# Two-layer trunk: attention with pooling, then state space with convolution

A Trainium2 kernel in Tile, and a series of changes to it. Each change is traced through the code, then its result is given.

The kernel runs a 512 by 1024 input through two layers: the first gates causal attention and running means, the second a chunked state-space scan and a 31-tap depthwise convolution. The projections in `proj_t`, `proj_cols` and `out_mm` stream weight blocks through `wblock`, split both operands into high and low float32r parts and issue three matmuls per product into PSUM banks. Side work is registered in the `after` lists and traced by `run_after` behind a named weight block, so these lists set the code order. In layer two, `su_turn` regroups a projection into `Ut[m]`, `s5_state` and `s5_out` compute block `m` and send it through DRAM into `yb[m]`, and `s5_yT` splits that with a ScalarE copy and a GpSimd subtract. Dependences between tile accesses order the engines, and a slot passes on only when every access to the old tile is done.

## The inputs

The reference program's inputs, by name, type and shape:

~~~text
x: float32 [1, 512, 1024]
pre_norm_g: float32 [2, 1024]
post_norm_g: float32 [2, 1024]
e_w_in: float32 [1, 1024, 3072]
e_pool_w: float32 [1, 4, 128, 128]
e_pool_scale: float32 [1, 512]
e_w_out: float32 [1, 1024, 1024]
o_w_in: float32 [1, 1024, 2560]
o_lam_re: float32 [1, 32, 64]
o_lam_im: float32 [1, 32, 64]
o_log_dt: float32 [1, 32]
o_b_re: float32 [1, 32, 64, 16]
o_b_im: float32 [1, 32, 64, 16]
o_c_re: float32 [1, 32, 16, 64]
o_c_im: float32 [1, 32, 16, 64]
o_d: float32 [1, 512]
o_glu_w: float32 [1, 512, 1024]
o_glu_b: float32 [1, 1024]
o_dw: float32 [1, 31, 512]
o_ln_g: float32 [1, 512]
o_ln_b: float32 [1, 512]
o_pw: float32 [1, 512, 512]
o_w_out: float32 [1, 1024, 1024]
~~~

## The kernel

This version passes the check below. Parts that the changes do not touch are left out, as marked.

~~~python
from collections import defaultdict
from contextlib import ExitStack, nullcontext
import math
import numpy as _np
import concourse.bacc as bacc
import concourse.bass as bass
import concourse.tile as tile
from concourse import mybir
from concourse._compat import with_exitstack
from concourse.bass_utils import run_bass_kernel_spmd
from concourse.masks import make_identity
F32 = mybir.dt.float32
F32R = mybir.dt.float32r
BF16 = mybir.dt.bfloat16
I32 = mybir.dt.int32
AF = mybir.ActivationFunctionType
ALU = mybir.AluOpType
AX = mybir.AxisListType
PSUM = bass.MemoryType.PSUM
DRAM = bass.MemoryType.DRAM
MUL, ADD, SUB, MAX, MIN = ALU.mult, ALU.add, ALU.subtract, ALU.max, ALU.min
T, D = 512, 1024
EPS = 1e-6
Q = 4
NCH = T // Q
NG, NS, NI = 32, 64, 16
GC = 8
NSET = NG // GC
KC = 31
WARM = 3
RND = 12582912.0
@with_exitstack
def tile_hybrid_trunk(ctx, tc, A):
    nc = tc.nc
    x, out = A["x"], A["out"]
    V, S, G = nc.vector, nc.scalar, nc.gpsimd
    const = ctx.enter_context(tc.tile_pool(name="const", bufs=1))
    hp = ctx.enter_context(tc.tile_pool(name="hp", bufs=2))
    xv = ctx.enter_context(tc.tile_pool(name="xv", bufs=8))
    wp = ctx.enter_context(tc.tile_pool(name="wp", bufs=4))
    sm = ctx.enter_context(tc.tile_pool(name="sm", bufs=8))
    pz = ctx.enter_context(tc.tile_pool(name="pz", bufs=4, space=PSUM))
    pt = ctx.enter_context(tc.tile_pool(name="pt", bufs=2, space=PSUM))
    dr = ctx.enter_context(tc.tile_pool(name="dr", bufs=8, space=DRAM))
    def f(ap):
        return ap.bitcast(F32)
    def tt(e, o, a, b, op):
        return e.tensor_tensor(o, a, b, op=op)
    def stt(e, o, a, s, b, op0, op1):
        e.scalar_tensor_tensor(o, a, s, b, op0=op0, op1=op1)
    def ts(e, o, a, s1, s2, op0, op1=None):
        if op1 is None:
            e.tensor_scalar(o, a, s1, None, op0=op0)
        else:
            e.tensor_scalar(o, a, s1, s2, op0=op0, op1=op1)
    def tcol(t):
        return slice(t * 128, (t + 1) * 128)
# ... lines 58 to 61 left out
    def rsqrt(v, n=1, t=None, seed=None):
        y = sm.tile([128, n], F32, tag=f"rsy{n}", name="rsy")
        if t is None:
            t = sm.tile([128, n], F32, tag=f"rst{n}", name="rst")
# ... lines 66 to 74 left out
    def root(v, bias, n=1):
        q, w, r = (sm.tile([128, n], F32, tag=f"{a}{n}", name=a) for a in ("rq", "rw", "rr"))
        S.activation(q, v, AF.Sqrt, bias=bias)
        ts(V, w, v, bias, -0.5, ADD, MUL)
        V.reciprocal(r, q)
        if n == 1:
            ts(V, q, r, w, r, MUL, MUL)
            ts(V, r, q, 1.5, r, ADD, MUL)
        else:
            stt(V, q, r, w, r, MUL, MUL)
            stt(V, r, q, 1.5, r, ADD, MUL)
        return r
    def mm3(p, sh, sl, mh, ml, start, stop):
        nc.tensor.matmul(p, sh, mh, start=start, stop=False)
        nc.tensor.matmul(p, sh, ml, start=False, stop=False)
        return nc.tensor.matmul(p, sl, mh, start=False, stop=stop)
    def split(hi, lo, src, eng=None):
        i = S.activation(hi, src, AF.Copy)
        tt(eng or V, lo, src, f(hi), SUB)
        return i
# ... lines 95 to 97 left out
    def wp_block():
        hi = wp.tile([128, 2, 512], F32R, tag="whi", name="whi")
        lo = wp.tile([128, 2, 512], F32R, tag="wlo", name="wlo")
        return hi, lo
    def add_group(name, ap, kord, segs, eng, gain=None, alloc=wp_block, by_input=False, by_output=False, j0=0):
        for j, k2 in enumerate(kord):
            index[name, j0 + j] = len(order)
            order.append((ap, k2, segs, eng, gain, alloc, by_input, by_output))
    def load(upto, parts=((0, 2),)):
        while loaded[0] < min(upto, len(order)):
            ap, k2, segs, *_, by_output = order[loaded[0]]
            b = Block()
            b.raw = wp.tile([128, 2, 512], F32, tag="raw", name="raw", bufs=3)
# ... lines 111 to 131 left out
    def prefetch(upto):
        while emitted[0] < min(upto, len(order)):
# ... lines 134 to 138 left out
            if gain is None and not by_input and not isinstance(hi, list):
                with tc.issue_after(hold[i]) if i in hold else nullcontext():
                    S.activation(hi, b.raw, AF.Copy)
                tt(eng, lo, b.raw, f(hi), SUB)
            for h in range(2):
# ... lines 144 to 147 left out
                elif isinstance(hi, list):
                    with tc.issue_after(hold[i]) if i in hold else nullcontext():
                        S.activation(hi[h], b.raw[:, h], AF.Copy)
                    tt(eng, lo[h], b.raw[:, h], f(hi[h]), SUB)
# ... lines 152 to 160 left out
    def wblock(name, j, ahead=3):
        i = index[name, j]
        prefetch(i + 1 + ahead)
        return blocks[i]
    after, last_mm = defaultdict(list), [None]
    def run_after(*key):
        for fn in after.pop(key, []):
            fn()
    def zbanks():
        return [pz.tile([128, 512], F32, tag="z", name="z") for _ in range(4)]
    def proj_t(name, sh, sl):
        z = zbanks()
        for j in range(4):
            w = wblock(name, j)
            for t in range(4):
                for i in range(2):
                    k = j * 2 + i
                    last_mm[0] = mm3(z[t], sh[k][:, tcol(t)], sl[k][:, tcol(t)], w.h[i], w.l[i], k == 0, k == 7).ins
            run_after(name, j)
        return z
    def proj_c(name, sh, sl, nk=8):
        z = zbanks()
        for j in range(nk // 2):
            proj_cols(z, name, j, 3, sh, sl, slice(0, T), nk)
            run_after(name, j)
        return z
    def proj_cols(z, name, j, ahead, sh, sl, hc, nk=8, ms=range(4)):
        w = wblock(name, j, ahead)
        for m in ms:
            for i in range(2):
                k = j * 2 + i
                b = mm3(z[m][:, hc], w.h[i][:, tcol(m)], w.l[i][:, tcol(m)], sh[k][:, hc], sl[k][:, hc],
                        k == 0, k == nk - 1)
        last_mm[0] = b.ins
    warm = const.tile([128, 1], F32, name="warm")
    V.memset(warm, 0.0)
    S.activation(warm, warm, AF.Square)
    ident = const.tile([128, 128], F32, name="ident")
    make_identity(nc, ident)
    l0 = ExitStack()
    ps = l0.enter_context(tc.tile_pool(name="ps", bufs=2, space=PSUM))
    wk = l0.enter_context(tc.tile_pool(name="wk", bufs=2))
    qp = l0.enter_context(tc.tile_pool(name="qp", bufs=5))
    l0p = {"pk": l0.enter_context(tc.tile_pool(name="pk", bufs=1))}
    pstk = ExitStack()
    pe = pstk.enter_context(tc.tile_pool(name="pe", bufs=1))
    def big():
        return qp.tile([128, 4, 512], F32, tag="qk", name="qk")
    def bigr():
        return qp.tile([128, 4, 512], F32R, tag="qk", name="qk")
    xa, xb = big(), big()
    xs0 = [(xx[:, 2 * i], xx[:, 2 * i + 1]) for xx in (xa, xb) for i in range(2)]
    def load_x(xs, t, hs=(0, 1)):
        for h in hs:
            nc.sync.dma_start(xs[h], x[0, tcol(t), h * 512:(h + 1) * 512])
    gcol = const.tile([128, 8], F32, name="gcol")
    gn = pe.tile([8, 128], F32, name="gn")
# ... lines 218 to 226 left out
    add_group("o00", A["e_w_out"][0], OK0, [(0, 512)], G)
    add_group("o01", A["e_w_out"][0], OK0, [(512, 512)], G, alloc=lambda: alt.pop(0)())
    alt = []
    add_group("sa", w1, K8, [(0, 256), (1024, 128), (1536, 128)], G, by_input=True)
    add_group("sb", w1, K8, [(256, 256), (1152, 128), (1664, 128)], G, by_input=True)
    add_group("ab1", w1, K8, [(1280, 256), (1792, 256)], G)
    add_group("gd", w1, K8, [(2048, 512)], G)
    add_group("gc", w1, K8, [(512, 512)], G)
    add_group("gl0", A["o_glu_w"][0], K4, [(0, 256), (512, 256)], G, by_output=True)
# ... lines 236 to 249 left out
    lamn = pe.tile([32, 2, 2, 64], F32, name="lamn")
    for i, nm in ((0, "o_lam_re"), (1, "o_lam_im")):
        nc.sync.dma_start(lamn[:, i], A[nm][0].unsqueeze(1).to_broadcast([32, 2, 64]))
    ldt = pe.tile([128, NG], F32, name="ldt")
# ... lines 254 to 256 left out
    cs = wk.tile([128, 4, 2, 32], F32, name="cs", bufs=1)
    nc.sync.dma_start(cs, A["rope"].rearrange("(t p) s c -> p t s c", p=128))
    mask = wk.tile([128, 128], F32, name="mask", bufs=1)
    nc.sync.dma_start(mask, A["mask"])
    def sumsq(src, jpool):
        ss = sm.tile([128, 1], F32, tag="ss", name="ss")
        jk = jpool.tile([128, 512], BF16, tag="junk", name="junk", bufs=1)
        S.activation(jk[:, 0:src.shape[-1]], src, AF.Square, scale=1.0 / 32.0, accum_out=ss)
        return ss
    def new_hT():
        hh = [hp.tile([128, 4, T], F32R, tag="hh", name=f"hh{k}") for k in range(2)]
        hl = [hp.tile([128, 4, T], F32R, tag="hl", name=f"hl{k}") for k in range(2)]
        return hh, hl
    def by_k(tiles):
        return [t[:, i] for t in tiles for i in range(4)]
    def to_hT(src, q, t, hh, hl):
        p = pt.tile([128, 4, 128], F32, tag="t", name="tp")
        for i in range(4):
            nc.tensor.transpose(p[:, i], src[:, tcol(i)], ident)
        return split(hh[q][:, :, tcol(t)], hl[q][:, :, tcol(t)], p)
    def wt():
        return wk.tile([128, 512], F32, tag="t", name="wt", bufs=5)
    p = pt.tile([128, 4, 128], F32, tag="t", name="tp")
    for _ in range(WARM):
        nc.tensor.matmul(p[:, 0], ident, ident, start=True, stop=True)
    p = pt.tile([128, 8], F32, tag="t", name="tp")
# ... lines 283 to 286 left out
    ssq = sm.tile([128, 2, 4], F32, tag="ssq", name="ssq", bufs=1)
    def hT0(t, qs):
        for q in qs:
            i = to_hT(xs0[t][q], q, t, *h0)
        return i.ins
    def ss0(t):
        for q in range(2):
            jk = wk.tile([128, 512], BF16, tag="junk", name="junk", bufs=1)
            S.activation(jk, xs0[t][q], AF.Square, scale=1.0 / 32.0, accum_out=ssq[:, q, t:t + 1])
    s2 = const.tile([128, 1], F32, name="s2")
    V.memset(s2[0:64], 1.0)
    V.memset(s2[64:128], -1.0)
    U = const.tile([128, 9, 2, 16], F32, name="U")
    rho = const.tile([128, NG], F32, name="rho")
    Pd, Gd = [], []
    Kd = dr.tile([NI, NG // 2, 2, Q, NI], F32, tag="kd", name="kd", bufs=1)
    par = {}
    def psm(name, n=NG):
        return pe.tile([128, n], F32, tag=name, name=name)
    def tmp():
        return pe.tile([128, NG], F32, tag="tmp", name="tmp", bufs=8)
    def e2k(tag, bufs=1):
        return pe.tile([128, 512], F32, tag=tag, name=tag, bufs=bufs)
# ... lines 310 to 357 left out
    def cmul(e, orr, oi, ar, ai, br, bi, x1, x2):
        tt(e, x1, ai, bi, MUL)
        tt(e, x2, ar, bi, MUL)
        tt(e, orr, ar, br, MUL)
        tt(e, orr, orr, x1, SUB)
        tt(e, oi, ai, br, MUL)
        tt(e, oi, oi, x2, ADD)
    DR = (slice(32, 64), slice(96, 128))
    def s5_loads():
        b1 = pe.tile([128, NG, NI], F32, name="b1")
        b2 = pe.tile([128, NG, NI], F32, name="b2")
        with nc.allow_non_contiguous_dma(reason="state-major parameters"):
            for dst, lo, nm in ((b1, 0, "o_b_re"), (b1, 64, "o_b_im"), (b2, 0, "o_b_im"), (b2, 64, "o_b_re")):
                nc.sync.dma_start(dst[lo:lo + 64], A[nm][0].rearrange("g p i -> p g i"))
        par.update(b1=b1, b2=b2)
    def s5_loads2():
        cn = e2k("e1", 2).rearrange("p (m a b) -> p m a b", m=4, a=2)
        for i, nm in ((0, "o_c_re"), (1, "o_c_im")):
            nc.sync.dma_start(cn[:, :, i], A[nm][0].rearrange("(m g) c p -> (g c) m p", m=4))
        dm = pe.tile([128, NG // 2, 2 * NI], F32, name="dm")
        for r in DR:
            nc.sync.dma_start(dm[r].rearrange("p g c -> p (g c)"), A["o_d"][0:1, :].broadcast_to([32, 512]))
        par.update(cn=cn, dm=dm)
    lam = pe.tile([128, 2, NG], F32, name="lam")
    def s5_lam():
        p = pt.tile([128, 2, NG], F32, tag="t", name="tp")
        for i in range(2):
            nc.tensor.transpose(p[:, i], lamn[:, i].rearrange("p a b -> p (a b)"), ident[0:32, 0:32])
        S.activation(lam, p, AF.Copy)
    def s5_small():
# ... lines 388 to 394 left out
        AR = pe.tile([128, Q + 1, NG], F32, name="AR")
        AI = pe.tile([128, Q + 1, NG], F32, name="AI")
# ... lines 397 to 430 left out
    def s5_bc():
        AR, AI, fr, fi = (par[n] for n in ("AR", "AI", "fr", "fi"))
        ct1 = pe.tile([128, NG, NI], F32, name="ct1")
        ct2 = pe.tile([128, NG, NI], F32, name="ct2")
        p = pt.tile([128, 512], F32, tag="t", name="tp")
        with tc.issue_after(q_end[0]):
            for m in range(4):
                nc.tensor.transpose(p[:, tcol(m)], par["cn"][:, m].rearrange("p a b -> p (a b)"), ident)
# ... lines 439 to 444 left out
        IC = pe.tile([128, 8, 128 + 2 * NI], F32, name="IC")
        G.tensor_copy(IC[:, :, 0:128], ident.unsqueeze(1).to_broadcast([128, 8, 128]))
        kk = pe.tile([128, NG // 2, 2 * NI], F32, name="kk")
        b1, b2 = par["b1"], par["b2"]
        def bc(ap):
            return ap.unsqueeze(2).to_broadcast([128, NG, NI])
# ... lines 451 to 457 left out
        GR = pe.tile([128, Q, NG], F32, name="GR")
        GI = pe.tile([128, Q, NG], F32, name="GI")
# ... lines 460 to 463 left out
    def s5_phasors():
        for k in range(9):
            uc, us = U[:, k, 0], U[:, k, 1]
            a1, a2 = (const.tile([128, 16], F32, tag=n, name=n, bufs=1) for n in ("pa1", "pa2"))
            if k:
                cmul(G, uc, us, U[:, k - 1, 0], U[:, k - 1, 1], U[:, k - 1, 0], U[:, k - 1, 1], a1, a2)
            tt(G, a1, uc, uc, MUL)
            tt(G, a2, us, us, MUL)
            tt(G, a1, a1, a2, ADD)
            ts(G, a1, a1, -0.5, 1.5, MUL, ADD)
            tt(G, uc, uc, a1, MUL)
            tt(G, us, us, a1, MUL)
    ev_, last_rope, q_end = {}, [None], [None]
    def s5_set_e(c):
# ... lines 478 to 482 left out
        with tc.issue_after(last_rope[0]) if c > 1 else nullcontext():
# ... lines 484 to 488 left out
            g1, g2 = (pe.tile([128, GC, Q, NI], F32, tag=n, name=n, bufs=b) for n, b in (("g1", 2), ("g2", 1)))
# ... lines 490 to 495 left out
        Gd.append(dr.tile([128, 512], F32, tag="gd", name="gd"))
        nc.sync.dma_start(Gd[c].rearrange("p (g q) -> p g q", g=GC), g1.rearrange("p g q i -> p g (q i)"))
    def s5_set_p(c):
# ... lines 499 to 501 left out
        for h in (0, 2):
            p = (ps if h else pt).tile([128, 2, 128 + 2 * NI], F32, tag="s" if h else "t", name="tp")
            with tc.issue_after(last_mm[0]) if c < 2 else nullcontext():
                for i in range(2):
                    nc.tensor.matmul(p[:, i], ev[:, h + i], IC[:, c % 2 * 4 + h + i], start=True, stop=True)
            S.activation(pv[:, h:h + 2], p[:, :, 0:128], AF.Copy)
            S.activation(kk[:, c * 4 + h:c * 4 + h + 2], p[:, :, 128:], AF.Copy)
        Pd.append(dr.tile([128, 512], F32, tag="pd", name="pd"))
        nc.sync.dma_start(Pd[c], pin)
        if c == NSET - 1:
            with nc.allow_non_contiguous_dma(reason="lag kernels"):
                for g, r in enumerate(DR):
                    o = slice(g * NI, g * NI + NI)
# ... lines 515 to 518 left out
    def late_loads():
        with tc.issue_after(ld_ins[0].ins):
            s5_loads()
        load(index["k", 2] + 1)
        with tc.issue_after(ld_ins[0].ins):
            s5_loads2()
    after["q", 0] += [late_loads]
    after["q", 0] += [s5_small, s5_phasors]
    after["v", 1] += [lambda: root0_row()]
    after["k", 0] += [s5_bc, lambda: s5_set_e(0)]
    after["k", 1] += [lambda: s5_set_e(1)]
    for c, key in enumerate((("v", 0), ("v", 0), ("v", 1), ("v", 2))):
        after[key] += [lambda c=c: s5_set_p(c)] + ([lambda c=c: s5_set_e(c + 2)] if c + 2 < NSET else [])
    def rope_evac(z, t):
        zv = z.rearrange("p (h d) -> p h d", h=4)
        q = wt().rearrange("p (h d) -> p h d", h=4)
        r = wk.tile([128, 4, 32], F32, tag="r", name="r")
        cosb = csr[:, t, 0].unsqueeze(1).to_broadcast([128, 4, 32])
        sinb = csr[:, t, 1].unsqueeze(1).to_broadcast([128, 4, 32])
        S.activation(q[:, :, 32:128], zv[:, :, 32:128], AF.Copy, scale=rc0[0][:, t:t + 1])
        tt(V, r[:, :, 0:16], zv[:, :, 16:32], sinb[:, :, 0:16], MUL)
        tt(V, r[:, :, 16:32], zv[:, :, 0:16], sinb[:, :, 16:32], MUL)
        tt(V, zv[:, :, 0:32], zv[:, :, 0:32], cosb, MUL)
        last_rope[0] = tt(V, q[:, :, 0:32], zv[:, :, 0:32], r, ADD).ins
        return q
    rc0 = []
    csf = cs.rearrange("p t s c -> p t (s c)")
    csr = cs
    rbc = wk.tile([128, T], F32, name="rbc", bufs=1)
    def root0():
        v = sm.tile([128, 4], F32, tag="v0", name="v0", bufs=1)
        stt(V, v, ssq[:, 0], EPS, ssq[:, 1], ADD, ADD)
        rc0.append(rsqrt(v, 4))
        tt(V, csf, csf, rc0[0].unsqueeze(2).to_broadcast([128, 4, 64]), MUL)
    def root0_row():
        p = pt.tile([128, 4, 128], F32, tag="t", name="tp")
        for t in range(4):
            nc.tensor.transpose(p[:, t], rc0[0][:, t:t + 1].to_broadcast([128, 128]), ident)
        S.activation(rbc, p.rearrange("p t n -> p (t n)"), AF.Copy)
    def q_first():
# ... lines 559 to 562 left out
        for st in steps:
# ... lines 564 to 568 left out
            elif st[0] == "x":
                with tc.issue_after(split0[2]):
                    ss0(st[1])
            elif st[0] == "h":
# ... lines 573 to 575 left out
            else:
                t, j = st
                for i in range(2):
                    k = j * 2 + i
                    last_mm[0] = mm3(z[t], h0h[k][:, tcol(t)], h0l[k][:, tcol(t)], w[j].h[i], w[j].l[i], k == 0, k == 7).ins
        q_end[0] = last_mm[0]
        return z
    qk = []
    for name, nxt in (("q", "k"), ("k", "v")):
# ... lines 585 to 588 left out
        def tr(t, qs=qs, th=th, tl=tl):
            p = pt.tile([128, 4, 128], F32, tag="t", name="tp")
            for h in range(4):
                nc.tensor.transpose(p[:, h], qs[t][:, h], ident)
            split(th[:, :, tcol(t)], tl[:, :, tcol(t)], p)
        after[nxt, 0] = [lambda tr=tr: (tr(0), tr(1))] + after[nxt, 0]
        after[nxt, 1] = [lambda tr=tr: (tr(2), tr(3))] + after[nxt, 1]
    qh, ql, kh, kl = qk
    scale = 1.0 / math.sqrt(128.0)
    Pn, Pt, vh, vl = {}, {}, [], []
    def open_l0():
        pstk.close()
        for nm in ("ph", "cp", "pu"):
            l0p[nm] = l0.enter_context(tc.tile_pool(name=nm, bufs=1))
    ATT = ((("v", 1), 0, 0), (("v", 2), 1, 0), (("v", 2), 0, 1),
           (("pg0", 0), 2, 0), (("pg0", 1), 1, 1), (("pg0", 1), 0, 2), (("pg0", 2), 2, 1), (("pg0", 3), 1, 2), (("pg0", 3), 0, 3),
           (("pg1", 0), 2, 2), (("pg1", 1), 1, 3), (("pg1", 2), 2, 3))
    def att_scores(h):
        for qi in range(4):
            nk = (qi + 1) * 128
            s = ps.tile([128, 512], F32, tag="s", name="s")
            mm3(s[:, :nk], qh[:, h, tcol(qi)], ql[:, h, tcol(qi)], kh[:, h, :nk], kl[:, h, :nk], True, True)
            tt(V, s[:, tcol(qi)], s[:, tcol(qi)], mask, ADD)
            m, nm, su, rs = (sm.tile([128, 1], F32, tag=n, name=n) for n in ("m", "nm", "su", "rs"))
            V.tensor_reduce(m, s[:, :nk], axis=AX.X, op=MAX)
            ts(V, nm, m, -scale, None, MUL)
            P = l0p["pk"].tile([128, 512], F32, tag="P", name="P", bufs=4)
# ... lines 616 to 619 left out
    def att_trans(h):
        for k in range(4):
            p = pt.tile([128, 512], F32, tag="t", name="tp")
            for qi in range(k, 4):
                nc.tensor.transpose(p[:, tcol(qi)], Pn[h, qi][:, tcol(k)], ident)
            ph = l0p["ph"].tile([128, 512 - 128 * k], F32R, tag=f"ph{k}", name="ph")
            pl = l0p["ph"].tile([128, 512 - 128 * k], F32R, tag=f"pl{k}", name="pl")
            split(ph, pl, p[:, k * 128:])
            Pt[h, k] = (ph, pl)
    att = []
    def att_pv(h):
        if not att:
            att.append(big())
        o = ps.tile([128, 512], F32, tag="s", name="o")
        for k in range(4):
            ph, pl = Pt[h, k]
            mm3(o[:, k * 128:], vh[k][:, tcol(h)], vl[k][:, tcol(h)], ph, pl, k == 0, k == 3)
        S.activation(att[0][:, h], o, AF.Copy)
    Td, tabs = dr.tile([2, 128, 16 * NCH], F32, tag="td", name="td", bufs=1), []
    def s5_tables():
        xx = l0p["cp"].tile([128, 2, 256], F32, name="xx")
        for h in range(2):
            c, s = (l0p["cp"].tile([128, 1024], F32, tag="ch", name="tab", bufs=4).rearrange("p (g c) -> p g c", c=NCH)
# ... lines 643 to 654 left out
    def tab_store(h):
        with tc.issue_after(ld_ins[0].ins):
            for i, w in enumerate(tabs[h]):
                nc.sync.dma_start(Td[i, :, h * 1024:h * 1024 + 1024], w.rearrange("p g c -> p (g c)"))
    after["v", 3] += [s5_tables]
    after["pg0", 3] += [lambda: tab_store(0)]
    after["pg1", 1] += [lambda: tab_store(1)]
    after["v", 2] += [open_l0]
    for key, fn, h in ATT:
        after[key] += [lambda fn=fn, h=h: (att_scores, att_trans, att_pv)[fn](h)]
    z = proj_t("v", h0h, h0l)
    for t in range(4):
        a = xv.tile([128, 512], F32R, tag="v", name="vh")
        b = xv.tile([128, 512], F32R, tag="v", name="vl")
# ... lines 669 to 673 left out
    pscale = const.tile([128, 4], F32, name="pscale")
    pwt = wt()
    pwh = pu.tile([128, 4, 128], F32R, name="pwh")
    pwl = pu.tile([128, 4, 128], F32R, name="pwl")
    rcnt = wk.tile([128, 4, 16], F32, name="rcnt", bufs=1)
    with nc.allow_non_contiguous_dma(reason="per-channel scales"):
        nc.sync.dma_start(pscale, A["e_pool_scale"][0].rearrange("(g p) -> p g", p=128))
    pwt = pwt.rearrange("p (g d) -> p g d", g=4)
# ... lines 682 to 686 left out
    def pool_branch(g, zg, zu):
        sgb[g] = pu.tile([128, 16 + 512], F32, tag="u", name="sgb", bufs=5)[:, 0:512]
        tt(V, sgb[g], zg, rbc, MUL)
        S.activation(sgb[g], sgb[g], AF.Silu)
        w = 2 << g
        u = pu.tile([128, 16 + 512], F32, tag="u", name="u", bufs=5)
# ... lines 693 to 696 left out
        while step < w:
            b = pu.tile([128, 16 + 512], F32, tag="u", name="ub", bufs=5)
# ... lines 699 to 706 left out
        mh = cp.tile([128, 512], F32R, tag="mh", name="mh")
        ml = cp.tile([128, 512], F32R, tag="ml", name="ml")
        split(mh, ml, m)
        ms[g] = (mh, ml)
    def pool_mm(g):
        y = ps.tile([128, 512], F32, tag="s", name="y")
        mm3(y, pwh[:, g], pwl[:, g], ms[g][0], ms[g][1], True, True)
        yc = wt()
        stt(V, yc, y, pscale[:, g:g + 1], sgb[g], MUL, MUL)
        chl = cp.tile([128, 1024], F32R, tag="ch", name="chl", bufs=4)
        ch[4 + g], cl[4 + g] = chl[:, 0:512], chl[:, 512:]
        split(ch[4 + g], cl[4 + g], yc)
    for n, nxt in ((0, "pg1"), (1, "ga")):
        z = proj_c(f"pg{n}", h0h, h0l)
        for i in range(2):
            g = 2 * n + i
            if g < 3:
                after[nxt, i] = [lambda g=g: pool_mm(g)] + after[nxt, i]
            pool_branch(g, z[i], z[2 + i])
    vec = const.tile([128, 4, 2], F32, name="vec")
    gb = const.tile([128, 8], F32, name="gb")
    dw = const.tile([128, 4, KC + 1], F32, name="dw")
    def conv_loads():
        par["dwn"] = pk.tile([128, 512], F32, tag="P", name="dwn", bufs=4)[0:KC]
        nc.sync.dma_start(par["dwn"], A["o_dw"][0])
        with nc.allow_non_contiguous_dma(reason="per-channel scales"):
            nc.sync.dma_start(vec[:, :, 0], A["o_ln_g"][0].rearrange("(m p) -> p m", p=128))
            nc.sync.dma_start(vec[:, :, 1], A["o_ln_b"][0].rearrange("(m p) -> p m", p=128))
            nc.sync.dma_start(gb, A["o_glu_b"][0].rearrange("(m p) -> p m", p=128))
    def conv_params():
        p = pt.tile([128, 4, KC + 1], F32, tag="t", name="tp")
        for m in range(4):
            nc.tensor.transpose(p[:, m, 0:KC], par["dwn"][:, tcol(m)], ident[0:KC, 0:KC])
        S.activation(dw[:, :, 0:KC], p[:, :, 0:KC], AF.Copy)
    gpost, gpre1 = [], []
    def load_gains():
        for lst, src in ((gpost, A["post_norm_g"][0:1]), (gpre1, A["pre_norm_g"][1:2])):
            for h in range(2):
                t_ = pk.tile([128, 512], F32, tag="P", name="gain", bufs=4)
                nc.sync.dma_start(t_, src[:, h * 512:(h + 1) * 512].broadcast_to([128, 512]))
                lst.append(t_)
    after["ga", 0] += [conv_loads]
    after["ga", 2] += [conv_params]
    after["ga", 2] += [load_gains]
    z = proj_c("ga", h0h, h0l)
    cah, cal = bigr(), bigr()
    for g in range(4):
        tt(V, z[g], z[g], rbc, MUL)
        if g == 1:
            pool_mm(3)
        S.activation(z[g], z[g], AF.Silu)
    for g in range(4):
        tt(V, z[g], z[g], att[0][:, g], MUL)
        ch[g], cl[g] = cah[:, g], cal[:, g]
        gated = split(ch[g], cl[g], z[g]).ins
        if g == 1:
            hold[index["o00", 3]] = gated
    for j in range(4):
        hold[index["o01", j]] = gated
    def out_mm(z, names, c, t, ch, cl, kord, ahead):
        for j, k2 in enumerate(kord):
            w = wblock(names, j, ahead(j))
            for i in range(2):
                k = k2 * 2 + i
                mm3(z, ch[k][:, tcol(t)], cl[k][:, tcol(t)], w.h[i][:, c], w.l[i][:, c],
                    j == 0 and i == 0, j == 3 and i == 1)
    alt += [lambda: (lambda a: (a[:, 0:2], a[:, 2:4]))(bigr()) for _ in range(3)]
    alt.append(lambda: [[pu.tile([128, 528], F32R, tag="u", name="ow", bufs=5)[:, 0:512] for _ in range(2)] for _ in range(2)])
    xt = [[xv.tile([128, 512], F32, tag="v", name="xh") for _ in range(2)] for _ in range(4)]
    with tc.issue_after(ld_ins[0].ins):
        for t in range(4):
            load_x(xt[t], t)
# ... lines 779 to 781 left out
    def next_hT(t, xn):
        for q in range(2):
            to_hT(xn[q], q, t, *h1)
    def root2(ss):
        se = sm.tile([128, 1], F32, tag="se", name="se")
        ts(V, se, ss[0], EPS, None, ADD)
        return root(ss[1], se)
    def add_norm(t, yg, ss):
# ... lines 790 to 796 left out
        if t == 3:
            S.activation(warm, r, AF.Sigmoid)
        xn = [wt(), wt()]
        for q in range(2):
# ... lines 801 to 803 left out
    z2 = [ps.tile([128, 512], F32, tag="s", name="z") for _ in range(2)]
# ... lines 805 to 810 left out
    for t, q in ((0, 0), (1, 0), (0, 1), (1, 1), (2, 0), (2, 1), (3, 0), (3, 1)):
        if t < 2 and not q:
            z = z2[t]
        else:
            z = (ps if t == 3 else pz).tile([128, 512], F32, tag="s" if t == 3 else "z", name="z")
            out_mm(z, f"o0{q}", full, t, ch, cl, OK0, lambda j: 3 - j)
        ss[t].append(sumsq(z, wk))
        yg[t].append(z)
# ... lines 819 to 821 left out
        if q:
            if t:
                next_hT(t - 1, xns[t - 1])
            xns.append(add_norm(t, yg[t], ss[t]))
    zb = zbanks()
    z_sa = zb[2:] + zb[:2]
    for j in range(4):
        proj_cols(z_sa, "sa", j, 3 - j, hh, hl, slice(0, 256))
# ... lines 830 to 834 left out
    pa = l1.enter_context(tc.tile_pool(name="pa", bufs=1, space=PSUM))
    ps = l1.enter_context(tc.tile_pool(name="ps1", bufs=1, space=PSUM))
    kp = l1.enter_context(tc.tile_pool(name="kp", bufs=4))
    sp = l1s.enter_context(tc.tile_pool(name="sp", bufs=1))
    sc = l1s.enter_context(tc.tile_pool(name="sc", bufs=2))
    def lt():
        return kp.tile([128, 512], F32, tag="lt", name="lt", bufs=4)
    ones = kp.tile([128, 128], F32, name="ones", bufs=1)
    V.memset(ones, 1.0 / 512.0)
    tb = sp.tile([128, NG // 2, 128], F32, name="tb")
    def toeplitz():
        G.memset(tb, 0.0)
        for g in range(2):
            for j in range(Q):
                i0 = (g * Q + j) * NI
                nc.sync.dma_start(tb[i0:i0 + NI, :, i0:g * 64 + 64], Kd[:, :, g, 0:Q - j].rearrange("i r q o -> i r (q o)"))
    sets, Ut, yb, yT = {}, {}, {}, [None] * 4
    def s5_load(m):
        p = sc.tile([128, 4, 128], F32, tag="p", name="pin", bufs=1)
        g = sc.tile([128, 8, 64], F32, tag="g", name="gout", bufs=1)
        nc.sync.dma_start(p.rearrange("p r n -> p (r n)"), Pd[m])
        nc.sync.dma_start(g.rearrange("p g n -> p (g n)"), Gd[m])
        rot = []
        for d in range(2):
            w = sc.tile([128, 8, NCH], F32, tag=f"rot{d}", name="rot", bufs=2)
            for h in range(2):
                nc.sync.dma_start(w[h * 64:h * 64 + 64].rearrange("p g c -> p (g c)"),
                                  Td[d, m // 2 * 64:m // 2 * 64 + 64, m % 2 * 8 * NCH:(m % 2 + 1) * 8 * NCH])
            rot.append(w)
        sets[m] = [p, g, None, rot]
    def su_turn(m, z):
        us = kp.tile([128, Q, NCH], F32, tag="yl", name="us")
        S.activation(us, z.rearrange("p (c j) -> p j c", j=Q), AF.Copy)
        ud = dr.tile([Q, 128, NCH], F32, tag="ud", name="ud", bufs=4)
        nc.sync.dma_start(ud.rearrange("j p c -> p j c"), us)
        Ut[m] = kp.tile([128, 4, NCH], F32, tag="yh", name="ug")
        for g in range(2):
            nc.sync.dma_start(Ut[m][g * 64:g * 64 + 64], ud.rearrange("j (i r g) c -> g (j i) r c", r=4, g=2)[g])
    def s5_state(m):
        sets[m][2] = []
        both = [pt.tile([128, 4, NCH], F32, tag="t", name="s") for _ in range(2)]
# ... lines 876 to 879 left out
        for h in range(2):
# ... lines 881 to 883 left out
            rd = sc.tile(sh, F32, tag="rd", name="rd", bufs=2)
# ... lines 885 to 887 left out
            sw = sc.tile(sh, F32, tag="sw", name="sw", bufs=3)
# ... lines 889 to 895 left out
            rw = sc.tile(sh, F32, tag="sw", name="rw", bufs=3)
            S.activation(rw[0:64], s[64:128], AF.Copy)
            S.activation(rw[64:128], s[0:64], AF.Copy, scale=-1.0)
            xf = sc.tile(sh, F32, tag="xf", name="xf", bufs=3)
# ... lines 900 to 905 left out
    def s5_out(m):
        _, gt, xf, _ = sets[m]
        y = ps.tile([128, 4, NCH], F32, tag="s", name="y")
        first = nc.tensor.matmul(y[:, 0], tb[:, m * 4], Ut[m][:, 0], start=True, stop=False).ins
        with tc.issue_after(first):
            for r in range(1, 4):
                nc.tensor.matmul(y[:, r], tb[:, m * 4 + r], Ut[m][:, r], start=False, stop=False)
        for r in range(4):
            for i in range(2):
                g = r * 2 + i
                nc.tensor.matmul(y[i * 64:i * 64 + 64, r], gt[:, g], xf[i][:, r], start=False, stop=r == 3)
        ysb = sc.tile([128, 4, NCH], F32, tag="ysb", name="ysb", bufs=1)
        S.activation(ysb, y, AF.Copy)
        yd = dr.tile([Q, NI, 4, 2, NCH], F32, tag="yd", name="yd", bufs=4)
        for g in range(2):
            nc.sync.dma_start(yd.rearrange("q i r g c -> g (q i) r c")[g], ysb[g * 64:g * 64 + 64])
        yb[m] = sc.tile([128, Q, NCH], F32, tag="yb", name="yb", bufs=1)
        nc.sync.dma_start(yb[m], yd.rearrange("q i r g c -> (i r g) q c"))
    def s5_yT(m):
        a = kp.tile([128, NCH, Q], F32R, tag="yh", name="yh")
        b = kp.tile([128, NCH, Q], F32R, tag="yl", name="yl")
        split(a, b, yb[m].rearrange("p q c -> p c q"), G)
        yT[m] = (a.rearrange("p c q -> p (c q)"), b.rearrange("p c q -> p (c q)"))
    gp, ca, ln = [None] * 4, [None] * 4, {}
    def conv_in(m, za, zb):
        g = kp.tile([128, 30 + T], F32, tag="gp", name="gp", bufs=4)
        G.memset(g[:, 0:30], 0.0)
        gate = S.activation(g[:, 30:], zb, AF.Sigmoid).ins
        tt(V, g[:, 30:], za, g[:, 30:], MUL)
        gp[m] = g
        return gate
    NP = (6, 4, 4, 12)
    taps = [(m, k) for m in range(4) for k in range(KC - NP[m])]
    ptaps = [(m, k) for m in range(4) for k in range(KC - NP[m], KC)]
    acc, pacc = {}, {}
    def ptap():
        m, k = ptaps.pop(0)
        src, c = gp[m][:, k:k + T], dw[:, m, k:k + 1]
        if m not in pacc:
            pacc[m] = kp.tile([128, T], F32, tag="pacc", name="pacc", bufs=2)
            S.activation(pacc[m], src, AF.Copy, scale=c)
        else:
            u = lt()
            S.activation(u, src, AF.Copy, scale=c)
            tt(G, pacc[m], pacc[m], u, ADD)
    def conv(n, n_p=3):
        for _ in range(n_p):
            if ptaps and gp[ptaps[0][0]] is not None:
                ptap()
        for _ in range(min(n, len(taps))):
            m, k = taps[0]
            if gp[m] is None:
                return
            taps.pop(0)
            src, c = gp[m][:, k:k + T], dw[:, m, k:k + 1]
            if k == 0:
                acc[m] = pa.tile([128, T], F32, tag="acc", name="acc")
                ts(V, acc[m], src, c, None, MUL)
                continue
            stt(V, acc[m], src, c, acc[m], MUL, ADD)
            if k == KC - NP[m] - 1:
                while any(i == m for i, _ in ptaps):
                    ptap()
                ca[m] = kp.tile([128, T], F32, tag="ca", name="ca", bufs=4)
                tt(V, ca[m], acc[m], pacc[m], ADD)
    def ln_mean():
# ... lines 972 to 974 left out
        mu = ps.tile([128, 512], F32, tag="s", name="mu")
        nc.tensor.matmul(mu, ones, s, start=True, stop=False)
        ln["mu"] = nc.tensor.matmul(mu, ones, ca[3], start=False, stop=True).ins
        for m in range(4):
            tt(V, ca[m], ca[m], mu, SUB)
        def sq(m):
            q = lt()
            S.activation(q, ca[m], AF.Square)
            return q
# ... lines 984 to 987 left out
    def ln_var():
        v = ps.tile([128, 4, 3], F32, tag="s", name="var")
        for t in range(4):
            nc.tensor.matmul(v[:, t, 0:1], ln["s"][:, tcol(t)], ones[:, 0:1], start=True, stop=False)
            ln["var"] = nc.tensor.matmul(v[:, t, 0:1], ln["q"][:, tcol(t)], ones[:, 0:1], start=False, stop=True).ins
        vv = sm.tile([128, 4], F32, tag="vv", name="vv")
        ts(V, vv, v[:, :, 0], EPS, None, ADD)
        ts(V, v[:, :, 1], v[:, :, 0], EPS, None, ADD)
        ln["r"] = rsqrt(v[:, :, 1], 4, v[:, :, 2], vv)
    def ln_out():
        rb = pt.tile([128, 4, 128], F32, tag="t", name="rb")
        for t in range(4):
            ln["rb"] = nc.tensor.transpose(rb[:, t], ln["r"][:, t:t + 1].to_broadcast([128, 128]), ident).ins
        for m in range(4):
            tt(V, ca[m], ca[m], rb.rearrange("p t n -> p (t n)"), MUL)
    after["sa", 0] += [toeplitz]
    for n in ("sb", "ab1", "gd", "gc"):
        for j in range(4):
            after[n, j] += [lambda: conv(8)]
    after["sa", 1] += [lambda: s5_load(0)]
    def s5_step(fn, m, key, ahead):
        def run():
            with tc.issue_after(last_mm[0]), tc.high_priority(ahead):
                fn(m)
        after[key] = [run] + after[key]
    for m, (a, b) in enumerate(zip((('sb', 1), ('sb', 2), ('ab1', 1), ('ab1', 2)), (('ab1', 1), ('ab1', 3), ('gd', 2), ('gc', 0)))):
        if m < 3:
            after[a] = [lambda m=m: s5_load(m + 1)] + after[a]
        s5_step(s5_state, m, a, 300)
        if m == 2:
            s5_step(s5_yT, m, b, 0)
        s5_step(s5_out, m, b, 0)
    for j in range(4):
        proj_cols(z_sa, "sa", j, 3 - j, hh, hl, slice(256, 512), ms=(2, 3))
    conv_in(0, *z_sa[2:])
    for j in range(4):
        proj_cols(z_sa, "sa", j, 3, hh, hl, slice(256, 512), ms=(0, 1))
        run_after("sa", j)
    for m in range(2):
        su_turn(m, z_sa[m])
    z = proj_c("sb", hh, hl)
    for m in range(2):
        su_turn(2 + m, z[m])
    conv_in(1, *z[2:])
    z = proj_c("ab1", hh, hl)
    gates = [conv_in(2 + i, z[i], z[2 + i]) for i in range(2)]
    with tc.issue_after(gates[1]):
        s5_yT(0)
    after["gd", 1] = [lambda: s5_yT(1)] + after["gd", 1]
    z = proj_c("gd", hh, hl)
    sgd = []
    for m in range(4):
        sgd.append(kp.tile([128, 512], F32, tag="sgd", name="sgd"))
        S.activation(sgd[m], z[m], AF.Silu)
    after["gc", 1] += [lambda: conv(len(taps))]
    after["gc", 2] += [ln_mean]
    after["gc", 3] += [ln_var]
    z = proj_c("gc", hh, hl)
    sgc = hp.tile([128, 4, T], F32, tag="hh", name="sgc")
    for m in range(4):
        gate = S.activation(sgc[:, m], z[m], AF.Silu).ins
    with tc.issue_after(gate):
        s5_yT(3)
    l1s.close()
    cv = l1.enter_context(tc.tile_pool(name="cv", bufs=2))
    gain = cv.tile([128, D], F32, name="gain", bufs=1)
    nc.sync.dma_start(gain, A["post_norm_g"][1:2, :].broadcast_to([128, D]))
    def ct():
        return cv.tile([128, 512], F32, tag="t", name="ct", bufs=6)
    ch, cl, sn = [], [], []
    def pw_bank(m):
        pool, tag = ((ps, "s"), (pt, "t"), (pa, "acc"), (pt, "t"))[m]
        return pool.tile([128, 512], F32, tag=tag, name="z")
    def ln_silu():
        for m in range(4):
            a = pw_bank(m)
            S.activation(a, ca[m], AF.Silu, scale=vec[:, m, 0:1], bias=vec[:, m, 1:2])
            nh = cv.tile([128, 512], F32R, tag="nh", name="nh", bufs=4)
            nl = cv.tile([128, 512], F32R, tag="nl", name="nl", bufs=4)
            split(nh, nl, a)
            sn.append((nh, nl))
    c1 = (hp.tile([128, 4, T], F32R, tag="hh", name="c1h"), hp.tile([128, 4, T], F32R, tag="hl", name="c1l"))
    yh, yl = [a for a, _ in yT], [b for _, b in yT]
    for n in range(2):
        z = zbanks()
        proj_cols(z, f"gl{n}", 0, 3, yh, yl, slice(0, T), 4)
        if n:
            ln_out()
        with tc.issue_after(ln["var"]) if n else nullcontext():
            proj_cols(z, f"gl{n}", 1, 3, yh, yl, slice(0, T), 4, (2, 3))
        with tc.issue_after(ln["mu"]):
            proj_cols(z, f"gl{n}", 1, 3, yh, yl, slice(0, T), 4, (0, 1))
        for i in range(2):
            m = 2 * n + i
            s = ct()
            S.activation(s, z[2 + i], AF.Sigmoid, bias=gb[:, 4 + m:5 + m])
            a = ct()
            stt(V, z[i], z[i], gb[:, m:m + 1], s, ADD, MUL)
            tt(V, a, z[i], sgc[:, m], MUL)
            split(c1[0][:, m], c1[1][:, m], a)
    ln_silu()
    c2 = (hp.tile([128, 4, T], F32R, tag="hh", name="c2h"), hp.tile([128, 4, T], F32R, tag="hl", name="c2l"))
    ch, cl = by_k((c1[0], c2[0])), by_k((c1[1], c2[1]))
    zo = zbanks()
    def o10(js):
        for j in js:
            w = wblock("o10", j)
            for t in range(4):
                for i in range(2):
                    k = j * 2 + i
                    mm3(zo[t], ch[k][:, tcol(t)], cl[k][:, tcol(t)], w.h[i], w.l[i], k == 0, k == 7)
    with tc.issue_after(ln["rb"]):
        o10((0, 1))
    for m in range(4):
# ... lines 1102 to 1107 left out
        a = ct()
        tt(V, a, z, sgd[m], MUL)
        split(c2[0][:, m], c2[1][:, m], a)
    o10((2, 3))
    z = zo
    s0, yg0 = [], []
    for t in range(4):
        s0.append(sumsq(z[t], cv))
        yg0.append(cv.tile([128, 512], F32, tag="y0", name="y0", bufs=4))
        tt(V, yg0[t], z[t], gain[:, 0:512], MUL)
    for t in range(4):
        yg1 = ct()
        se = sm.tile([128, 1], F32, tag="se", name="se")
        ts(V, se, s0[t], EPS, None, ADD)
        cols = (slice(0, 256), slice(256, 512)) if t == 3 else (full,)
        for c in cols:
            z = pz.tile([128, 512], F32, tag="z", name="z")
            out_mm(z[:, c], "o11", c, t, ch, cl, OK1, lambda j: 3 - j)
            s1 = sumsq(z[:, c], cv)
            if c is cols[-1]:
# ... lines 1128 to 1136 left out
_INS = ("x", "pre_norm_g", "post_norm_g", "e_w_in", "e_pool_w", "e_pool_scale", "e_w_out",
        "o_w_in", "o_lam_re", "o_lam_im", "o_log_dt", "o_b_re", "o_b_im", "o_c_re", "o_c_im", "o_d",
        "o_glu_w", "o_glu_b", "o_dw", "o_ln_g", "o_ln_b", "o_pw", "o_w_out")
def _constants():
    pos = _np.arange(T, dtype=_np.float64)
    ang = pos[:, None] * _np.power(500000.0, -_np.arange(0, 32, 2) / 32.0)[None, :]
    c, s = _np.cos(ang), _np.sin(ang)
    rope = _np.stack([_np.concatenate([c, c], 1), _np.concatenate([-s, s], 1)], 1).astype(_np.float32)
    i = _np.arange(128)
    mask = _np.where(i[None, :] <= i[:, None], 0.0, -1e30).astype(_np.float32)
    rcnt = _np.stack([1.0 / _np.minimum(_np.arange(16) + 1, w) for w in (2, 4, 8, 16)]).astype(_np.float32)
    return {"rope": rope, "mask": mask, "rcnt": rcnt}
def kernel(**inputs):
    arrays = {n: _np.ascontiguousarray(_np.asarray(inputs[n])) for n in _INS}
    arrays.update(_constants())
    nc = bacc.Bacc("TRN2", target_bir_lowering=False, num_devices=1)
    aps = {n: nc.dram_tensor(n, a.shape, mybir.dt.from_np(a.dtype), kind="ExternalInput").ap()
           for n, a in arrays.items()}
    aps["out"] = nc.dram_tensor("out", (1, T, D), F32, kind="ExternalOutput").ap()
    with tile.TileContext(nc, schedule_with_timeline_sim=True) as tc:
        tile_hybrid_trunk(tc, aps)
    res = run_bass_kernel_spmd(nc, [arrays], core_ids=[0])
    return _np.asarray(res.results[0]["out"])
~~~

## The check

Each version is built for the chip and then run in the instruction-level simulator with its race detector on. The run must end, and the outputs must be finite and agree with the reference within bounds. A version can fail by a data race (a PSUM bank conflict among them), a semaphore race, a deadlock, NaN or inf, wrong values, a read of memory that it has not written, or a refusal by the build. The simulator fills memory that was never written with NaN and refuses most reads of bytes that still belong to an earlier tile. Tile gives a tile its slot at its first write; tiles of one tag take their slots in the order in which the code first writes them, while other ready work may be reordered; a deadlock over slots is found when the kernel is built.

## Change 1, to the kernel above

~~~diff
--- before.py
+++ after.py
@@ -930,10 +930,9 @@
     def conv_in(m, za, zb):
         g = kp.tile([128, 30 + T], F32, tag="gp", name="gp", bufs=4)
         G.memset(g[:, 0:30], 0.0)
-        gate = S.activation(g[:, 30:], zb, AF.Sigmoid).ins
+        S.activation(g[:, 30:], zb, AF.Sigmoid)
         tt(V, g[:, 30:], za, g[:, 30:], MUL)
         gp[m] = g
-        return gate
     NP = (6, 4, 4, 12)
     taps = [(m, k) for m in range(4) for k in range(KC - NP[m])]
     ptaps = [(m, k) for m in range(4) for k in range(KC - NP[m], KC)]
@@ -1014,8 +1013,7 @@
         if m < 3:
             after[a] = [lambda m=m: s5_load(m + 1)] + after[a]
         s5_step(s5_state, m, a, 300)
-        if m == 2:
-            s5_step(s5_yT, m, b, 0)
+        s5_step(s5_yT, m, b, 0)
         s5_step(s5_out, m, b, 0)
     for j in range(4):
         proj_cols(z_sa, "sa", j, 3 - j, hh, hl, slice(256, 512), ms=(2, 3))
@@ -1030,10 +1028,8 @@
         su_turn(2 + m, z[m])
     conv_in(1, *z[2:])
     z = proj_c("ab1", hh, hl)
-    gates = [conv_in(2 + i, z[i], z[2 + i]) for i in range(2)]
-    with tc.issue_after(gates[1]):
-        s5_yT(0)
-    after["gd", 1] = [lambda: s5_yT(1)] + after["gd", 1]
+    for i in range(2):
+        conv_in(2 + i, z[i], z[2 + i])
     z = proj_c("gd", hh, hl)
     sgd = []
     for m in range(4):
~~~

The change runs `s5_yT` through `s5_step` directly behind `s5_out` for all four `m`, drops the separate calls for blocks 0 and 1, and keeps `s5_yT(3)` after "gc". Two things are to be checked: whether every `yh` and `yl` tile gets a slot whose release does not depend on that tile, and whether each `yb[m]` stays in its single slot until its last `s5_yT(m)` has read it.

`kp` gives `yh` and `yl` four slots each. `su_turn` fills them with four `Ut[m]` and four `us` before "ab1" starts. A `us` is last read by the DMA into `ud`, a `Ut[m]` by the matmuls of `s5_out(m)`, which read no `yb`. `s5_step` prepends, so `s5_out(m)`, registered second, is traced ahead of `s5_yT(m)`. The calls for blocks 0 to 3 take the four freed slots. The fifth call replaces `yT[3]`, so the first pair for block 3 has no reader beyond its own `split` and frees its slots for the second pair. No tile waits on its own release.

`yb` has `bufs=1` in `sc`. The code order is out 0, yT 0, out 1, yT 1, out 2, yT 2, out 3, yT 3, yT 3. For `m` below 3, every reader of `yb[m]` is traced before the DMA that fills `yb[m+1]`, and its `yh` and `yl` tiles come first too. The second read of `yb[3]` holds up no later `yb` and stands before `l1s.close()`.

Verdict: it passes the check.

Result: the version passed the check.

## Change 2, on top of change 1

~~~diff
--- before.py
+++ after.py
@@ -930,9 +930,10 @@
     def conv_in(m, za, zb):
         g = kp.tile([128, 30 + T], F32, tag="gp", name="gp", bufs=4)
         G.memset(g[:, 0:30], 0.0)
-        S.activation(g[:, 30:], zb, AF.Sigmoid)
+        gate = S.activation(g[:, 30:], zb, AF.Sigmoid).ins
         tt(V, g[:, 30:], za, g[:, 30:], MUL)
         gp[m] = g
+        return gate
     NP = (6, 4, 4, 12)
     taps = [(m, k) for m in range(4) for k in range(KC - NP[m])]
     ptaps = [(m, k) for m in range(4) for k in range(KC - NP[m], KC)]
@@ -1041,9 +1042,7 @@
     z = proj_c("gc", hh, hl)
     sgc = hp.tile([128, 4, T], F32, tag="hh", name="sgc")
     for m in range(4):
-        gate = S.activation(sgc[:, m], z[m], AF.Silu).ins
-    with tc.issue_after(gate):
-        s5_yT(3)
+        S.activation(sgc[:, m], z[m], AF.Silu)
     l1s.close()
     cv = l1.enter_context(tc.tile_pool(name="cv", bufs=2))
     gain = cv.tile([128, D], F32, name="gain", bufs=1)
~~~

The change removes the `s5_yT(3)` call behind the last `sgc` activation and makes `conv_in` return its Sigmoid instruction again. Two things are to be checked: whether the `s5_step` call at `("gc", 0)` sets `yT[3]` from a loaded `yb[3]` before the "gl0" matmuls use it, and whether every reader of `yb[3]` is traced before `l1s.close()`.

The list `after["gc", 0]` starts as one `conv(8)`. `s5_step(s5_yT, m, b, 0)` prepends to it, then `s5_step(s5_out, m, b, 0)` prepends again, so `run_after` traces `s5_out(3)`, `s5_yT(3)`, `conv(8)`. `s5_out(3)` starts the DMA into `yb[3]`, and `split` reads that tile, so the access history orders the copy behind the load. The call stores its pair in `yT[3]`. `yh, yl = [a for a, _ in yT], [b for _, b in yT]` runs after "gc", and "gl0" reads index 3 only in its block 1. Four `s5_yT` calls need four `yh` slots. The four `Ut[m]` leave them, the last after matmuls that need no `yT`, so `yT[3]` is in place.

`yb[3]` takes the one `yb` slot after `s5_yT(2)`, traced at `("gd", 2)`, has read `yb[2]`. Its only readers are now the ScalarE copy and the GpSimd subtract of that one `split`. Both are traced inside `proj_c("gc", hh, hl)`, which returns before `l1s.close()`. The value that `conv_in` returns again is used by no one.

Verdict: it passes the check.

Result: the version passed the check.

## Change 3, to the kernel above

~~~diff
--- before.py
+++ after.py
@@ -1038,7 +1038,9 @@
     sgd = []
     for m in range(4):
         sgd.append(kp.tile([128, 512], F32, tag="sgd", name="sgd"))
-        S.activation(sgd[m], z[m], AF.Silu)
+        gate = S.activation(sgd[m], z[m], AF.Silu).ins
+    with tc.issue_after(gate):
+        s5_yT(1)
     after["gc", 1] += [lambda: conv(len(taps))]
     after["gc", 2] += [ln_mean]
     after["gc", 3] += [ln_var]
~~~

The change adds a call of `s5_yT(1)` after the four `sgd` activations, ordered behind the last of them, and leaves the call at `("gd", 1)` in place. Two things are to be checked: whether the `yb` slot passes from `yb[1]` to `yb[2]` without a cycle through the first-write order of `yh` and `yl`, and whether those tags have a free slot for each tile.

`yb` has one slot in `sc`. `s5_out(2)` and then `s5_yT(2)` are traced at `("gd", 2)`, and the added `s5_yT(1)` comes after `proj_c("gd", hh, hl)`, behind the last `sgd` activation. It still reads `yb[1]`, so the release of `yb[1]` depends on it as well as on the call at `("gd", 1)`.

The DMA into `yb[2]` needs the single slot, which `yb[1]` holds. `yb[1]` is released only after the added `s5_yT(1)`. The `yh` tile of that call is first written after the `yh` tile of `s5_yT(2)`, since the code writes that one first. The first write of `s5_yT(2)` is `S.activation(hi, src, AF.Copy)` with `yb[2]` as `src`, so it waits for the DMA into `yb[2]`. That closes the circle.

Slots of `yh` and `yl` are not what is short. Five `yh` tiles follow the four `Ut[m]`, and the first pair for block 1 is freed after its own `split`, because `yT[1]` is replaced. The first-write order keeps those slots from the added call, and the build cannot finish.

Verdict: it deadlocks.

Result: the version deadlocked.

~~~text
DeadlockException: Deadlock detected!
Tile yb_3923 (needed by I-3924, InstDMACopy from kernel.py::923) is waiting for a slot of tag 'yb' (without tag= or offset=, a tile's tag is its name) of pool 'sc' (bufs=1); all of that tag's slots are held by yb_3755.
Tile whi_4287 (needed by I-4289, InstActivation from kernel.py::141) is waiting for a slot of tag 'whi' (without tag= or offset=, a tile's tag is its name) of pool 'wp' (bufs=4); all of that tag's slots are held by whi_4085, whi_4129, whi_4182, whi_4257.
Tile z_4331 (needed by I-4341, InstMatmult from kernel.py::88) is waiting for a slot of tag 'z' (without tag= or offset=, a tile's tag is its name) of pool 'pz' (bufs=4); all of that tag's slots are held by z_4253, z_4254, z_4255, z_4256.
[cut]
~~~

## Change 4, on top of change 2

~~~diff
--- before.py
+++ after.py
@@ -1029,8 +1029,10 @@
         su_turn(2 + m, z[m])
     conv_in(1, *z[2:])
     z = proj_c("ab1", hh, hl)
-    for i in range(2):
-        conv_in(2 + i, z[i], z[2 + i])
+    gates = [conv_in(2 + i, z[i], z[2 + i]) for i in range(2)]
+    with tc.issue_after(gates[1]):
+        s5_yT(0)
+    after["gd", 1] = [lambda: s5_yT(1)] + after["gd", 1]
     z = proj_c("gd", hh, hl)
     sgd = []
     for m in range(4):
~~~

The change adds `s5_yT(0)` behind `gates[1]` and `s5_yT(1)` at `("gd", 1)`, while the `s5_step` calls of `s5_yT` for all four `m` stay. Two things are to be checked: whether the `yh` and `yl` tiles can be slotted for every call, and whether `yb[0]` can be released to `yb[1]` without waiting on a tile that is first written after `s5_yT(1)`'s.

`s5_yT` is now called six times, in the code order 0, 1, 0, 1, 2, 3: at `("ab1", 1)`, `("ab1", 3)`, behind `gates[1]`, at `("gd", 1)`, `("gd", 2)` and `("gc", 0)`. `yh` has four slots, held first by the four `Ut[m]`. The second calls for blocks 0 and 1 replace `yT[0]` and `yT[1]`, so the first pairs die after their own `split`. Four slots from `Ut[m]` and two from those pairs cover six tiles, and `yl` counts the same way with `us`.

`yb` has one slot. The DMA into `yb[1]`, in `s5_out(1)` at `("ab1", 3)`, needs it while `yb[0]` holds it. `yb[0]` is released only when both `s5_yT(0)` calls have read it, the second traced after all of "ab1". That call's `yh` tile is first written after the tile of the `s5_yT(1)` at `("ab1", 3)`. The latter's first write copies from `yb[1]`, whose DMA is waiting for the slot. The circle is closed: `yb[0]` never leaves and `yb[1]` never arrives.

Verdict: it deadlocks.

Result: the version deadlocked.

~~~text
DeadlockException: Deadlock detected!
Tile yb_3759 (needed by I-3760, InstDMACopy from kernel.py::923) is waiting for a slot of tag 'yb' (without tag= or offset=, a tile's tag is its name) of pool 'sc' (bufs=1); all of that tag's slots are held by yb_3610.
Tile whi_4291 (needed by I-4293, InstActivation from kernel.py::141) is waiting for a slot of tag 'whi' (without tag= or offset=, a tile's tag is its name) of pool 'wp' (bufs=4); all of that tag's slots are held by whi_4093, whi_4137, whi_4190, whi_4261.
Tile raw_4343 (needed by I-4344, InstDMACopy from kernel.py::122) is waiting for a slot of tag 'raw' (without tag= or offset=, a tile's tag is its name) of pool 'wp' (bufs=3); all of that tag's slots are held by raw_4194, raw_4265, raw_4295.
[cut]
~~~

## Change 5, to the kernel above

~~~diff
--- before.py
+++ after.py
@@ -1014,7 +1014,7 @@
         if m < 3:
             after[a] = [lambda m=m: s5_load(m + 1)] + after[a]
         s5_step(s5_state, m, a, 300)
-        if m == 2:
+        if m > 1:
             s5_step(s5_yT, m, b, 0)
         s5_step(s5_out, m, b, 0)
     for j in range(4):
@@ -1033,21 +1033,20 @@
     gates = [conv_in(2 + i, z[i], z[2 + i]) for i in range(2)]
     with tc.issue_after(gates[1]):
         s5_yT(0)
-    after["gd", 1] = [lambda: s5_yT(1)] + after["gd", 1]
     z = proj_c("gd", hh, hl)
     sgd = []
     for m in range(4):
         sgd.append(kp.tile([128, 512], F32, tag="sgd", name="sgd"))
-        S.activation(sgd[m], z[m], AF.Silu)
+        gate = S.activation(sgd[m], z[m], AF.Silu).ins
+    with tc.issue_after(gate):
+        s5_yT(1)
     after["gc", 1] += [lambda: conv(len(taps))]
     after["gc", 2] += [ln_mean]
     after["gc", 3] += [ln_var]
     z = proj_c("gc", hh, hl)
     sgc = hp.tile([128, 4, T], F32, tag="hh", name="sgc")
     for m in range(4):
-        gate = S.activation(sgc[:, m], z[m], AF.Silu).ins
-    with tc.issue_after(gate):
-        s5_yT(3)
+        S.activation(sgc[:, m], z[m], AF.Silu)
     l1s.close()
     cv = l1.enter_context(tc.tile_pool(name="cv", bufs=2))
     gain = cv.tile([128, D], F32, name="gain", bufs=1)
~~~

The change moves `s5_yT(1)` from `("gd", 1)` to behind the last `sgd` activation, and `s5_yT(3)` from after "gc" into an `s5_step` at `("gc", 0)`. Two things are to be checked: whether `s5_yT(3)` follows the last use of the `yh` and `yl` slots it takes, and whether the order of `s5_yT(2)` and `s5_yT(1)` agrees with the order in which `yb` is filled.

`if m > 1:` registers `s5_yT(3)` at `("gc", 0)`, and `s5_step` prepends `s5_out(3)` ahead of it. The four `s5_yT` calls need four `yh` slots, and the four `Ut[m]` leave them after the matmuls of `s5_out(m)`, which read no `yb`. The `us` tiles leave `yl` after their DMA into `ud`. `s5_yT(3)` therefore follows the last code use of the slots it takes.

`yb` is filled in the order 0, 1, 2, 3 through one slot: `s5_out(1)` at `("ab1", 3)`, `s5_out(2)` at `("gd", 2)`. The readers stand in the order 0, 2, 1, 3, because `s5_yT(2)` is traced at `("gd", 2)` and `s5_yT(1)` only after the `sgd` activations.

The DMA into `yb[2]` waits for the slot that `yb[1]` holds. `yb[1]` is released only after `s5_yT(1)`. Its `yh` tile is first written after that of `s5_yT(2)`, whose copy reads `yb[2]` and so waits for that DMA. Each step waits on the next, and the schedule cannot be completed.

Verdict: it deadlocks.

Result: the version deadlocked.

~~~text
DeadlockException: Deadlock detected!
Tile yb_3919 (needed by I-3920, InstDMACopy from kernel.py::923) is waiting for a slot of tag 'yb' (without tag= or offset=, a tile's tag is its name) of pool 'sc' (bufs=1); all of that tag's slots are held by yb_3755.
Tile whi_4283 (needed by I-4285, InstActivation from kernel.py::141) is waiting for a slot of tag 'whi' (without tag= or offset=, a tile's tag is its name) of pool 'wp' (bufs=4); all of that tag's slots are held by whi_4085, whi_4129, whi_4182, whi_4253.
Tile z_4327 (needed by I-4337, InstMatmult from kernel.py::88) is waiting for a slot of tag 'z' (without tag= or offset=, a tile's tag is its name) of pool 'pz' (bufs=4); all of that tag's slots are held by z_4249, z_4250, z_4251, z_4252.
[cut]
~~~
